# Attention stage reworked from one head at a time to pairs of heads, with doubled turned-probability and output buffers

A Trainium2 kernel in raw Bass, reviewed for correctness before it was run.

## The reference

~~~python
import jax
import jax.numpy as jnp
from jax import lax
import numpy as np
D_MODEL = 1024
BATCH = 1
SEQ = 1024
DEPTH = 1
MIX_W = D_MODEL
M_HEADS = 4
M_HEAD_DIM = MIX_W // (2 * M_HEADS)
M_W = M_HEADS * M_HEAD_DIM
M_CHUNK = 128
CONV_K = 5
N_GATE = 4 * M_HEADS
A_HEADS = 4
A_V_DIM = (MIX_W - M_W) // A_HEADS
A_NOPE = A_V_DIM
A_ROPE = A_NOPE // 2
A_W = A_HEADS * A_V_DIM
Q_LORA = 3 * D_MODEL // 8
KV_LORA = D_MODEL // 4
ROPE_BASE = 10000.0
Q_BLOCK = 128
N_GROUPS = 4
EXP_PER_GROUP = 8
N_EXPERTS = N_GROUPS * EXP_PER_GROUP
TOP_K = 2
D_EXPERT = D_MODEL // 2
MOE_BLOCK = 128
POS_OFFSET_MAX = 1024
LN_EPS = 1e-5
RMS_EPS = 1e-6
IN_SIZES = (M_W, M_W, M_W, M_W, N_GATE, Q_LORA, KV_LORA, A_ROPE)
N_IN = 4 * M_W + N_GATE + Q_LORA + KV_LORA + A_ROPE
kernel_name = 'hymba_mlstm_mla_hmoe_deepnorm_encoder'
def _split_points(sizes):
    pts, acc = [], 0
    for s in sizes[:-1]:
        acc += s
        pts.append(acc)
    return pts
def _layernorm(x):
    xf = x.astype(jnp.float32)
    mu = jnp.mean(xf, -1, keepdims=True)
    var = jnp.mean(jnp.square(xf - mu), -1, keepdims=True)
    return (xf - mu) * lax.rsqrt(var + LN_EPS)
def _post_ln(z, g, b):
    return (_layernorm(z) * g.astype(jnp.float32) + b.astype(jnp.float32)).astype(z.dtype)
def _rmsnorm(x, g):
    xf = x.astype(jnp.float32)
    y = xf * lax.rsqrt(jnp.mean(jnp.square(xf), -1, keepdims=True) + RMS_EPS)
    return (y * g.astype(jnp.float32)).astype(x.dtype)
def _rope_tables(positions):
    half = A_ROPE // 2
    inv = ROPE_BASE ** (-jnp.arange(half, dtype=jnp.float32) / half)
    ang = positions.astype(jnp.float32)[..., None] * inv
    return jnp.cos(ang), jnp.sin(ang)
def _rope(x, cos, sin):
    xf = x.astype(jnp.float32)
    x1, x2 = jnp.split(xf, 2, axis=-1)
    return jnp.concatenate([x1 * cos - x2 * sin, x2 * cos + x1 * sin], -1).astype(x.dtype)
def _mlstm_scan(q, k, v, i_pre, f_pre):
    B, H, S, dk = q.shape
    dv = v.shape[-1]
    L = M_CHUNK
    nc = S // L
    f32 = jnp.float32
    def chunks(t):
        return jnp.moveaxis(t.reshape((B, H, nc, L) + t.shape[3:]), 2, 0)
    qc, kc, vc = chunks(q.astype(f32)), chunks(k.astype(f32)), chunks(v.astype(f32))
    ic = chunks(i_pre.astype(f32))
    lfc = chunks(jax.nn.log_sigmoid(f_pre.astype(f32)))
    past_mask = jnp.tril(jnp.ones((L, L), dtype=bool))
    def step(carry, inp):
        c_mat, n_vec, m_prev = carry
        qb, kb, vb, ib, lfb = inp
        b = jnp.cumsum(lfb, axis=-1)
        d_log = b[..., :, None] - b[..., None, :] + ib[..., None, :]
        d_log = jnp.where(past_mask, d_log, -jnp.inf)
        inter = b + m_prev[..., None]
        m_t = jnp.maximum(inter, jnp.max(d_log, -1))
        w = jnp.exp(d_log - m_t[..., None])
        s = jnp.einsum('bhtd,bhsd->bhts', qb, kb) * w
        a = jnp.exp(inter - m_t)
        num = a[..., None] * jnp.einsum('bhtd,bhde->bhte', qb, c_mat) + jnp.einsum('bhts,bhse->bhte', s, vb)
        den = a * jnp.einsum('bhtd,bhd->bht', qb, n_vec) + jnp.sum(s, -1)
        h = num / jnp.maximum(jnp.abs(den), jnp.exp(-m_t))[..., None]
        b_end = b[..., -1]
        g = b_end[..., None] - b + ib
        m_new = jnp.maximum(b_end + m_prev, jnp.max(g, -1))
        wg = jnp.exp(g - m_new[..., None])
        decay = jnp.exp(b_end + m_prev - m_new)
        kw = kb * wg[..., None]
        c_new = decay[..., None, None] * c_mat + jnp.einsum('bhsd,bhse->bhde', kw, vb)
        n_new = decay[..., None] * n_vec + jnp.sum(kw, axis=2)
        return (c_new, n_new, m_new), h
    init = (jnp.zeros((B, H, dk, dv), f32), jnp.zeros((B, H, dk), f32), jnp.zeros((B, H), f32))
    _, h = lax.scan(step, init, (qc, kc, vc, ic, lfc))
    return jnp.moveaxis(h, 0, 2).reshape(B, H, S, dv)
def _block_attention(q_nope, q_rope, k_nope, k_rope, v):
    B, S, H, _ = q_nope.shape
    dv = v.shape[-1]
    nb = S // Q_BLOCK
    scale = (A_NOPE + A_ROPE) ** -0.5
    def to_blocks(t):
        return jnp.swapaxes(t.reshape((B, nb, Q_BLOCK) + t.shape[2:]), 0, 1)
    def attend(blk):
        qn, qr = blk
        s = jnp.einsum('bqhd,bkhd->bhqk', qn, k_nope) + jnp.einsum('bqhr,bkr->bhqk', qr, k_rope)
        p = jax.nn.softmax(s.astype(jnp.float32) * scale, axis=-1)
        return jnp.einsum('bhqk,bkhd->bqhd', p.astype(v.dtype), v)
    out = lax.map(attend, (to_blocks(q_nope), to_blocks(q_rope)))
    return jnp.swapaxes(out, 0, 1).reshape(B, S, H * dv)
def _mixer(u, cos, sin, w_in, conv_w, conv_b, gate_b, mh_norm_g, q_norm_g, kv_norm_g,
           w_uq, w_ukv, attn_norm_g, w_out):
    B, S, _ = u.shape
    dt = u.dtype
    proj = u @ w_in
    qm, km, vm, om, gates, cq, ckv, kr = jnp.split(proj, _split_points(IN_SIZES), axis=-1)
    qk = jnp.concatenate([qm, km], -1)
    qk = lax.conv_general_dilated(qk, conv_w[:, None, :], window_strides=(1,),
                                  padding=[(CONV_K // 2, CONV_K // 2)],
                                  dimension_numbers=('NWC', 'WIO', 'NWC'),
                                  feature_group_count=2 * M_W) + conv_b
    qm, km = jnp.split(jax.nn.silu(qk), 2, axis=-1)
    def heads(t):
        return t.reshape(B, S, M_HEADS, M_HEAD_DIM).transpose(0, 2, 1, 3)
    q = heads(qm) * (M_HEAD_DIM ** -0.5)
    k = heads(km)
    v = heads(vm)
    g = gates.astype(jnp.float32).reshape(B, S, 4, M_HEADS) + gate_b.astype(jnp.float32)
    i_fw, f_fw, i_bw, f_bw = g.transpose(2, 0, 3, 1)
    h_fw = _mlstm_scan(q, k, v, i_fw, f_fw)
    flip = lambda t: jnp.flip(t, axis=2)
    h_bw = flip(_mlstm_scan(flip(q), flip(k), flip(v), flip(i_bw), flip(f_bw)))
    h = (h_fw + h_bw).transpose(0, 2, 1, 3)
    mu = jnp.mean(h, -1, keepdims=True)
    var = jnp.mean(jnp.square(h - mu), -1, keepdims=True)
    h = (h - mu) * lax.rsqrt(var + LN_EPS) * mh_norm_g.astype(jnp.float32).reshape(M_HEADS, M_HEAD_DIM)
    h_m = (jax.nn.sigmoid(om.astype(jnp.float32)) * h.reshape(B, S, M_W)).astype(dt)
    cq = _rmsnorm(cq, q_norm_g)
    qa = (cq @ w_uq).reshape(B, S, A_HEADS, A_NOPE + A_ROPE)
    q_nope, q_rope = qa[..., :A_NOPE], qa[..., A_NOPE:]
    q_rope = _rope(q_rope, cos[:, :, None, :], sin[:, :, None, :])
    ckv = _rmsnorm(ckv, kv_norm_g)
    kv = (ckv @ w_ukv).reshape(B, S, A_HEADS, A_NOPE + A_V_DIM)
    k_nope, v_a = kv[..., :A_NOPE], kv[..., A_NOPE:]
    k_rope = _rope(kr, cos, sin)
    o_a = _block_attention(q_nope, q_rope, k_nope, k_rope, v_a)
    h_a = _rmsnorm(o_a, attn_norm_g)
    return jnp.concatenate([h_m, h_a], -1) @ w_out
def _hier_moe(u, w_rg, b_rg, w_re, b_re, w_gate, w_up, w_down):
    B, S, D = u.shape
    dt = u.dtype
    T = B * S
    A = T * TOP_K
    f32 = jnp.float32
    xt = u.reshape(T, D)
    g_logits = (xt @ w_rg).astype(f32) + b_rg.astype(f32)
    g_prob = jax.nn.softmax(g_logits, -1)
    _, g_idx = lax.top_k(g_logits, 1)
    g_w = jnp.take_along_axis(g_prob, g_idx, axis=1)
    e_logits = ((xt @ w_re).astype(f32) + b_re.astype(f32)).reshape(T, N_GROUPS, EXP_PER_GROUP)
    e_in = jnp.take_along_axis(e_logits, g_idx[:, :, None], axis=1)[:, 0]
    top_v, top_i = lax.top_k(e_in, TOP_K)
    w_pair = jax.nn.softmax(top_v, -1) * g_w
    eid = (g_idx * EXP_PER_GROUP + top_i).reshape(A)
    tok = jnp.repeat(jnp.arange(T, dtype=jnp.int32), TOP_K)
    wts = w_pair.reshape(A)
    order = jnp.argsort(eid)
    se, stok, sw = eid[order], tok[order], wts[order]
    counts = jnp.bincount(eid, length=N_EXPERTS)
    starts = jnp.cumsum(counts) - counts
    pcounts = (counts + MOE_BLOCK - 1) // MOE_BLOCK * MOE_BLOCK
    pends = jnp.cumsum(pcounts)
    pstarts = pends - pcounts
    dest = pstarts[se] + (jnp.arange(A) - starts[se])
    n_slots = A + N_EXPERTS * MOE_BLOCK
    n_blocks = n_slots // MOE_BLOCK
    slot_tok = jnp.full((n_slots,), T, jnp.int32).at[dest].set(stok)
    slot_w = jnp.zeros((n_slots,), f32).at[dest].set(sw)
    x_pad = jnp.concatenate([xt, jnp.zeros((1, D), dt)], 0)
    xbuf = x_pad[slot_tok].reshape(n_blocks, MOE_BLOCK, D)
    block_e = jnp.minimum(jnp.searchsorted(pends, jnp.arange(n_blocks) * MOE_BLOCK, side='right'),
                          N_EXPERTS - 1)
    def run_block(args):
        xb, e = args
        hdn = jax.nn.silu(xb @ w_gate[e]) * (xb @ w_up[e])
        return hdn @ w_down[e]
    out = lax.map(run_block, (xbuf, block_e)).reshape(n_slots, D)
    y = jnp.zeros((T + 1, D), dt).at[slot_tok].add(out * slot_w[:, None].astype(dt))[:T]
    return y.reshape(B, S, D)
def setup_inputs(seed: int = 0) -> dict:
    key = jax.random.key(seed)
    ks = iter(jax.random.split(key, 48))
    f32 = jnp.float32
    L, D = DEPTH, D_MODEL
    beta = (8.0 * DEPTH) ** -0.25
    def nrm(shape, scale):
        return scale * jax.random.normal(next(ks), shape, f32)
    x = nrm((BATCH, SEQ, D), 1.0)
    c = nrm((BATCH, D), 1.0)
    positions = (jnp.arange(SEQ, dtype=jnp.int32)[None, :]
                 + jax.random.randint(next(ks), (BATCH, 1), 0, POS_OFFSET_MAX, dtype=jnp.int32))
    fb = jnp.linspace(3.0, 6.0, M_HEADS, dtype=f32)
    zb = jnp.zeros((M_HEADS,), f32)
    gate_base = jnp.stack([zb, fb, zb, fb])
    return {
        'x': x,
        'c': c,
        'positions': positions,
        'w_ada': nrm((L, D, 6 * D), 0.5 * D ** -0.5),
        'b_ada': nrm((L, 6 * D), 0.02),
        'w_in': nrm((L, D, N_IN), D ** -0.5),
        'conv_w': nrm((L, CONV_K, 2 * M_W), CONV_K ** -0.5),
        'conv_b': nrm((L, 2 * M_W), 0.02),
        'gate_b': gate_base[None] + nrm((L, 4, M_HEADS), 0.1),
        'mh_norm_g': 1.0 + nrm((L, M_W), 0.02),
        'q_norm_g': 1.0 + nrm((L, Q_LORA), 0.02),
        'kv_norm_g': 1.0 + nrm((L, KV_LORA), 0.02),
        'w_uq': nrm((L, Q_LORA, A_HEADS * (A_NOPE + A_ROPE)), Q_LORA ** -0.5),
        'w_ukv': nrm((L, KV_LORA, A_HEADS * (A_NOPE + A_V_DIM)), KV_LORA ** -0.5),
        'attn_norm_g': 1.0 + nrm((L, A_W), 0.02),
        'w_out': nrm((L, MIX_W, D), beta * MIX_W ** -0.5),
        'ln1_g': 1.0 + nrm((L, D), 0.02),
        'ln1_b': nrm((L, D), 0.02),
        'w_rg': nrm((L, D, N_GROUPS), D ** -0.5),
        'b_rg': nrm((L, N_GROUPS), 0.01),
        'w_re': nrm((L, D, N_EXPERTS), D ** -0.5),
        'b_re': nrm((L, N_EXPERTS), 0.01),
        'w_gate': nrm((L, N_EXPERTS, D, D_EXPERT), D ** -0.5),
        'w_up': nrm((L, N_EXPERTS, D, D_EXPERT), D ** -0.5),
        'w_down': nrm((L, N_EXPERTS, D_EXPERT, D), beta * D_EXPERT ** -0.5),
        'ln2_g': 1.0 + nrm((L, D), 0.02),
        'ln2_b': nrm((L, D), 0.02),
    }
def reference(x, c, positions, w_ada, b_ada, w_in, conv_w, conv_b, gate_b, mh_norm_g,
              q_norm_g, kv_norm_g, w_uq, w_ukv, attn_norm_g, w_out, ln1_g, ln1_b,
              w_rg, b_rg, w_re, b_re, w_gate, w_up, w_down, ln2_g, ln2_b):
    dt = x.dtype
    alpha = (2.0 * DEPTH) ** 0.25
    cos, sin = _rope_tables(positions)
    c_act = jax.nn.silu(c)
    for l in range(DEPTH):
        mod = c_act @ w_ada[l] + b_ada[l]
        sh1, sc1, g1, sh2, sc2, g2 = jnp.split(mod, 6, axis=-1)
        u = (_layernorm(x) * (1.0 + sc1[:, None, :]) + sh1[:, None, :]).astype(dt)
        y = _mixer(u, cos, sin, w_in[l], conv_w[l], conv_b[l], gate_b[l], mh_norm_g[l],
                   q_norm_g[l], kv_norm_g[l], w_uq[l], w_ukv[l], attn_norm_g[l], w_out[l])
        x = _post_ln(alpha * x + (1.0 + g1[:, None, :]) * y, ln1_g[l], ln1_b[l])
        u = (_layernorm(x) * (1.0 + sc2[:, None, :]) + sh2[:, None, :]).astype(dt)
        y = _hier_moe(u, w_rg[l], b_rg[l], w_re[l], b_re[l], w_gate[l], w_up[l], w_down[l])
        x = _post_ln(alpha * x + (1.0 + g2[:, None, :]) * y, ln2_g[l], ln2_b[l])
    return x
_drawn_inputs = setup_inputs
def setup_inputs(seed=0):
    import zlib
    import numpy as np
    out = dict(_drawn_inputs(seed))
    spreads = {}
    factors = {'conv_b': 8.0,
     'mh_norm_g': 22.0,
     'q_norm_g': 8.0,
     'kv_norm_g': 4.097,
     'attn_norm_g': 14.253,
     'b_rg': 8.0,
     'b_re': 5.828,
     'ln2_g': 7.73,
     'ln2_b': 7.83}
    for name, (base, spread) in spreads.items():
        noise = np.random.default_rng([zlib.crc32(name.encode()), seed]).standard_normal(out[name].shape)
        drawn = base * np.exp(spread * noise) if base else spread * noise
        out[name] = jnp.asarray(drawn.astype(out[name].dtype))
    for name, factor in factors.items():
        out[name] = (out[name] * factor).astype(out[name].dtype)
    return out
~~~

## The kernel before

This version passed the check below.

Parts that the change does not touch are left out, as marked.

~~~python
from contextlib import ExitStack
import numpy as np
import concourse.bass as bass
from concourse import mybir
F32 = mybir.dt.float32
I32 = mybir.dt.int32
ALU = mybir.AluOpType
ACT = mybir.ActivationFunctionType
AX = mybir.AxisListType.X
P = 128
D = 1024
T = 1024
TT = T // P
KD = D // P
H = 4
HD = 128
QL, KVL, RO = 384, 256, 64
NTOK = 1744
E, EG, NG = 32, 8, 4
FE = 512
KF = FE // P
NB = (2 * T + E * (P - 1)) // P + 1
LN_EPS, RMS_EPS = 1e-5, 1e-6
ALPHA = 2.0 ** 0.25
QSCALE = HD ** -0.5
ASCALE = (HD + RO) ** -0.5
BIG = 1e30
EARLY = 2 * D // 512
GATED = 4
LATE = 4 * D // 512 - GATED
OOB = 4096
C_ID, C_UFW, C_UBW, C_E127, C_E0, C_ONE, C_MFW, C_MBW, C_US = (i * P for i in range(9))
C_SEL = 9 * P
C_IM99 = C_SEL + H * P
C_INV = C_IM99 + 32
C_IOTA = C_INV + 32
C_END = C_IOTA + NB
# ... lines 38 to 55 left out
class Chain:
    def __init__(self, eng, sem):
        self.eng, self.sem, self.n, self.off = eng, sem, 0, 0
    def link(self, ins):
        ins.then_inc(self.sem, 1)
        self.n += 1
        self.eng.wait_ge(self.sem, self.off + self.n if self.n else self.off)
    def enter(self, i, per):
        self.base, self.per = self.n, per
        self.off = i * per
# ... lines 66 to 69 left out
class Kernel:
# ... lines 71 to 75 left out
    def sb(self, name, shape, dt=F32, ctx=None):
        return (ctx or self.ctx).enter_context(self.nc.sbuf_tensor(name, shape, dt))
    def sem(self, name):
        self.live.append(self.nc.alloc_semaphore(name=name))
# ... lines 80 to 84 left out
    def scratch_dram(self):
        d = lambda n, s, dt=F32: self.nc.dram_tensor(n, s, dt, kind="Internal").ap()
# ... lines 87 to 90 left out
    def build(self):
        nc = self.nc
        with self.ctx:
            self.ps = self.ctx.enter_context(nc.psum_tensor("ps", [P, 8, 512], F32))
# ... lines 95 to 184 left out
    def project_tokens(self):
# ... lines 186 to 197 left out
        with ExitStack() as x, nc.Block() as block:
# ... lines 199 to 213 left out
            def _(pool):
                nc.gpsimd.memset(self.vaug[:, :, :, HD:HD + 1], 1.0).then_inc(s_one, 1)
            @block.vector
            def _(dve):
# ... lines 218 to 257 left out
            def _(act):
# ... lines 259 to 262 left out
                def std(t):
                    act.wait_ge(s_var, t + 1)
                    nc.scalar.activation(ve[:, 1:2], ve[:, 0:1], ACT.Sqrt).then_inc(s_std, 1)
                def turned(t, j):
                    act.wait_ge(s_tr, t + 1)
                    act.wait_ge(s_g[3], t + 1)
                    nc.scalar.copy(uTt[:, j].rearrange("p k t -> p (k t)"), ps[:, 0:2, :].rearrange("p a b -> p (a b)")).then_inc(s_uT, 1)
                    nc.scalar.copy(self.uT[:, :, bass.ds(t * P, P)],
                                   ps[:, 0:2, :].rearrange("p a (b t) -> p (a b) t", t=P)).then_inc(s_uTf, 1)
# ... lines 272 to 296 left out
            def _(pe):
                pe.sem_inc(s_g[3], 2)
                pe.wait_ge(s_wt, 16 * KD)
                def turn(t, j, i):
                    pe.wait_ge(s_u[j], i + 1)
                    pe.wait_ge(s_uTf, t + 2)
# ... lines 303 to 325 left out
    def project_channels(self):
# ... lines 327 to 335 left out
        with ExitStack() as x, nc.Block() as block:
# ... lines 337 to 348 left out
            MAGIC = 12582912.0
            TWO_PI_HI = 6.28125
            TWO_PI_LO = float(2 * np.pi - 6.28125)
# ... lines 352 to 377 left out
            def _(act):
# ... lines 379 to 388 left out
                with act.Fori(0, 4) as i:
                    for j in range(2):
                        act.wait_ge(s_mm[j], i + 2)
                        act.wait_ge(s_cv[j], i + 1)
                        nc.scalar.copy(raw[:, j, 2:T + 2], ps[:, 2 * j:2 * j + 2, :].rearrange("p a b -> p (a b)")).then_inc(s_raw[j], 1)
                        act.wait_ge(s_cv[j], i + 2)
                        nc.scalar.activation(self.qkT[:, bass.ds(i * 2 + j, 1), :], acc[:, j:j + 1, :], ACT.Silu).then_inc(s_act[j], 1)
# ... lines 396 to 448 left out
    def mlstm_gates(self, up):
# ... lines 450 to 465 left out
        with ExitStack() as x, nc.Block() as block:
# ... lines 467 to 532 left out
            def _(act):
                def late(n):
                    act.wait_ge(s_late, n + 1)
                    nc.scalar.activation(modf[:, (EARLY + n) * 512:(EARLY + n + 1) * 512], ps[:, 7, :], ACT.Identity,
                                         bias=0.0 if (EARLY + n) // 2 == 3 else 1.0).then_inc(s_lcp, 1)
                act.wait_ge(s_nf, 1)
                nc.scalar.activation(flat(nf[:]), flat(nf[:]), ACT.Exp).then_inc(s_e, 1)
                act.wait_ge(s_e, 1)
                nc.scalar.activation(flat(nf[:]), flat(nf[:]), ACT.Ln, bias=1.0).then_inc(s_l, 1)
                for n in range(3):
                    late(n)
                act.wait_ge(s_mb, 1)
                nc.scalar.activation(flat(self.emm[:]), flat(mcol[:, 0]), ACT.Exp, scale=-1.0).then_inc(s_fin, 1)
                for n in range(3, GATED):
                    late(n)
                act.wait_ge(s_f, 1)
                nc.scalar.activation(flat(self.wg[:]), flat(self.wg[:]), ACT.Exp).then_inc(s_fin, 1)
                nc.scalar.activation(flat(self.dec[:]), flat(self.dec[:]), ACT.Exp).then_inc(s_fin, 1)
            @block.tensor
            def _(pe):
# ... lines 553 to 595 left out
    def mlstm(self, up):
        nc, ps = self.nc, self.ps
        N = ("kc", "mb", "sc", "kt", "mask", "z", "w", "y", "a", "p", "q", "kw", "o", "cm", "cn", "h")
        S = {n: [self.sem(f"ml_{n}{d}") for d in range(2)] for n in N}
        s_v, s_c0 = self.sem("ml_dve"), self.sem("ml_state0")
        self.hdir = self.uT[:].rearrange("p (d a) (c n) -> p d (a c) n", d=2, c=2)
        with ExitStack() as x, nc.Block() as block:
# ... lines 603 to 609 left out
            def _(act):
                a = nc.scalar
                with act.Fori(0, TT) as i:
                    for d in range(2):
                        c = chunk(i, d)
                        act.wait_ge(S["kt"][d], i + 1)
                        a.copy(kc[:, d], self.qkT[:, 4:8, bass.ds(c * P, P)]).then_inc(S["kc"][d], 1)
                    for d in range(2):
                        act.wait_ge(S["z"][d], i + 1)
                        act.wait_ge(S["p"][d], i + 1)
                        a.activation(w[:, d], mm_[:, d], ACT.Exp).then_inc(S["w"][d], 1)
                        act.wait_ge(S["y"][d], i + 2)
                        a.activation(ab[:, d], ab[:, d], ACT.Exp).then_inc(S["a"][d], 1)
            @block.tensor
            def _(pe):
# ... lines 625 to 666 left out
            def _(dve):
# ... lines 668 to 679 left out
                with dve.Fori(0, TT) as i:
# ... lines 681 to 698 left out
                    for d in range(2):
# ... lines 700 to 707 left out
                        v.tensor_tensor(self.hdir[:, d, bass.ds(c, 1), :].rearrange("p a (b h e) -> p (a b) h e", b=2, h=2),
                                        po[:, :, :, 0:HD], den4.to_broadcast([P, 2, 2, HD]), ALU.mult).then_inc(S["h"][d], 1)
                        dve.wait_ge(S["cm"][d], i + 2)
                        pc = ps[:, 5:7, 0:2 * hn].rearrange("p b (h e) -> p b h e", h=2)
# ... lines 712 to 716 left out
    def mlstm_norm(self):
# ... lines 718 to 720 left out
        G = TT * H
# ... lines 722 to 725 left out
        with ExitStack() as x, nc.Block() as block:
# ... lines 727 to 757 left out
            def _(pool):
                pool.wait_ge(s_g, 16)
                pool.wait_ge(s_sig, 1)
                nc.gpsimd.tensor_tensor(self.hm[:], self.hm[:], g[:].unsqueeze(1).to_broadcast([P, TT, H * HD]), ALU.mult).then_inc(s_gm, 1)
            @block.scalar
            def _(act):
# ... lines 764 to 777 left out
            def _(dve):
# ... lines 779 to 785 left out
                ch.link(v.tensor_reduce(sm[:], sqv, AX, ALU.add))
                v.tensor_scalar(sm[:], sm[:], 1.0 / HD, LN_EPS, ALU.mult, ALU.add).then_inc(s_var, 1)
                dve.wait_ge(s_std, 1)
                ch.link(v.reciprocal(sm[:], sm[:]))
# ... lines 790 to 797 left out
    def latent_projections(self, at):
# ... lines 799 to 808 left out
        NL = QL // P + KVL // P
        with ExitStack() as x, nc.Block() as block:
            wof, nq, nkv = self.wo[:].rearrange("p k n -> p (k n)"), QL // P * H * (HD + RO), KVL // P * H * 2 * HD
            wq = wof[:, 0:nq].rearrange("p (k n) -> p k n", k=QL // P)
            wkv = wof[:, nq:nq + nkv].rearrange("p (k n) -> p k n", k=KVL // P)
            gg = self.sb("lat_g", [P, NL], ctx=x)
            tn = self.sb("lat_tile", [P, QL + KVL + 2 * RO], ctx=x)
            cT = self.sb("latT", [P, 2, NL, P], ctx=x)
            qr = self.sb("qr_tile", [P, H, RO], ctx=x)
            tmp = self.sb("qr_tmp", [P, H, 32], ctx=x)
            @block.sync
# ... lines 820 to 830 left out
            def _(dve):
                v = nc.vector
                ch = Chain(dve, s_v)
                for s in (s_kne, s_qrot):
                    dve.sem_inc(s, 1)
                def norm(t):
                    dve.wait_ge(s_tr, t + 1)
                    ch.link(v.tensor_tensor(tn[:, 0:QL].unsqueeze(1), self.cq[:, bass.ds(t, 1), :],
                                            self.rlat[:, 0, bass.ds(t, 1)].unsqueeze(2).to_broadcast([P, 1, QL]), ALU.mult))
                    v.tensor_tensor(tn[:, QL:QL + KVL].unsqueeze(1), self.ckv[:, bass.ds(t, 1), :],
                                    self.rlat[:, 1, bass.ds(t, 1)].unsqueeze(2).to_broadcast([P, 1, KVL]), ALU.mult).then_inc(s_n, 1)
                def rotate(t):
                    dve.wait_ge(s_kn, t + 1)
                    v.tensor_copy(self.knT[:, :, bass.ds(t * P, P)], ps[:, 3, :].rearrange("p (h t) -> p h t", h=H)).then_inc(s_kne, 1)
                    dve.wait_ge(s_qr, t + 1)
                    dve.wait_ge(s_qrt, t + 1)
                    pq = ps[:, 4, 0:H * RO].rearrange("p (h e) -> p h e", h=H)
                    x1, x2 = pq[:, :, 0:32], pq[:, :, 32:64]
                    sn = self.tab[:, 0, bass.ds(t, 1), :].to_broadcast([P, H, 32])
# ... lines 850 to 857 left out
                with dve.Fori(0, TT // 2 - 1) as i:
                    ch.enter(i, 12)
                    for j in range(2):
                        norm(i * 2 + j + 1)
# ... lines 862 to 867 left out
            def _(act):
                a = nc.scalar
                for s in (s_qne, s_vae, s_tre, s_qrte):
                    act.sem_inc(s, 1)
                act.wait_ge(s_gg, 32)
                def key_tile(t):
                    act.wait_ge(s_tr, t + 1)
                    a.copy(tn[:, QL + KVL:].rearrange("p (a b c) -> p a b c", a=1, b=2), self.kr2[:, bass.ds(t, 1)]).then_inc(s_kr, 1)
                def turned(t, j):
                    act.wait_ge(s_tr, t + 2)
                    for l in range(NL):
                        op = a.mul(cT[:, j, l, :], ps[:, l // 4, (l % 4) * P:(l % 4 + 1) * P], gg[:, l:l + 1])
                    op.then_inc(s_cT, 1)
                    a.copy(self.krT[:, bass.ds(t * P, P)], ps[:, NL // 4, (NL % 4) * P:(NL % 4 + 1) * P]).then_inc(s_tre, 1)
                def copies(t):
                    act.wait_ge(s_qn, t + 1)
                    a.copy(self.qnT[:, bass.ds(t, 1)], ps[:, 2, :].rearrange("p (a h t) -> p a h t", a=1, h=H)).then_inc(s_qne, 1)
                    act.wait_ge(s_va, t + 1)
                    a.copy(self.va[:, bass.ds(t, 1), :], ps[:, 5, :].rearrange("p (a n) -> p a n", a=1)).then_inc(s_vae, 1)
                    act.wait_ge(s_qrt, t + 2)
                    a.copy(self.qrT[:, bass.ds(t, 1)], ps[:, 6, 0:2 * P].rearrange("p (a b t) -> p a b t", a=1, b=2)).then_inc(s_qrte, 1)
                key_tile(0)
                turned(0, 0)
                with act.Fori(0, TT // 2 - 1) as i:
                    for j in range(2):
                        key_tile(i * 2 + j + 1)
                        turned(i * 2 + j + 1, 1 - j)
                        copies(i * 2 + j)
                key_tile(TT - 1)
                turned(TT - 1, 1)
                copies(TT - 2)
                copies(TT - 1)
            @block.tensor
            def _(pe):
                m_ = nc.tensor
                ident = self.c(C_ID)
                pe.sem_inc(s_tr, 1)
                pe.sem_inc(s_qrt, 1)
                pe.wait_ge(s_w, 32)
                nq = QL // P
                def turn(t):
                    pe.wait_ge(s_n, t + 1)
                    pe.wait_ge(s_kr, t + 1)
                    pe.wait_ge(s_tre, t + 1)
                    for j in range(NL + 1):
                        m = m_.transpose(ps[:, j // 4, (j % 4) * P:(j % 4 + 1) * P], tn[:, j * P:(j + 1) * P], ident)
                    m.then_inc(s_tr, 1)
                def products1(t, j):
                    pe.wait_ge(s_cT, t + 1)
                    pe.wait_ge(s_qrot, t + 1)
                    for k in range(nq):
                        m = m_.matmul(ps[:, 4, 0:H * RO], cT[:, j, k, :], wq[:, k, :].rearrange("p (h e) -> p h e", h=H)[:, :, HD:],
                                      start=k == 0, stop=k == nq - 1)
                    m.then_inc(s_qr, 1)
                    pe.wait_ge(s_kne, t + 1)
                    for h in range(H):
                        for k in range(KVL // P):
                            m = m_.matmul(ps[:, 3, h * P:(h + 1) * P], wkv[:, k, h * 256:h * 256 + P], cT[:, j, nq + k, :],
                                          start=k == 0, stop=k == KVL // P - 1)
                    m.then_inc(s_kn, 1)
                def products2(t, j):
                    pe.wait_ge(s_qne, t + 1)
                    for h in range(H):
                        for k in range(nq):
                            m = m_.matmul(ps[:, 2, h * P:(h + 1) * P], wq[:, k, h * 192:h * 192 + P], cT[:, j, k, :],
                                          start=k == 0, stop=k == nq - 1)
                    m.then_inc(s_qn, 1)
                    pe.wait_ge(s_vae, t + 1)
                    for k in range(KVL // P):
                        m = m_.matmul(ps[:, 5, :], cT[:, j, nq + k, :], wkv[:, k, :].rearrange("p (h e) -> p h e", h=H)[:, :, HD:],
                                      start=k == 0, stop=k == KVL // P - 1)
                    m.then_inc(s_va, 1)
                    pe.wait_ge(s_qrot, t + 2)
                    pe.wait_ge(s_qrte, t + 1)
                    for pair in range(2):
                        m = m_.transpose(ps[:, 6, pair * P:(pair + 1) * P], qr[:, 2 * pair:2 * pair + 2, :].rearrange("p h e -> p (h e)"), ident)
                    m.then_inc(s_qrt, 1)
                turn(0)
                with pe.Fori(0, TT // 2 - 1) as i:
                    for j in range(2):
                        products1(i * 2 + j, j)
                        turn(i * 2 + j + 1)
                        products2(i * 2 + j, j)
                products1(TT - 2, 0)
                turn(TT - 1)
                products2(TT - 2, 0)
                products1(TT - 1, 1)
                products2(TT - 1, 1)
    def attend(self):
        nc, ps = self.nc, self.ps
        s_q, s_S, s_nm, s_p, s_t, s_td, s_ta, s_o, s_oe, s_v, s_mx = (self.sem(n) for n in (
            "q_tile", "scores", "neg_max", "probs", "probs_turned", "pT_dve", "pT_act", "attn_out", "attn_copied", "att_dve", "maxed"))
        with ExitStack() as x, nc.Block() as block:
            qs = self.sb("qs_tile", [P, H, P], ctx=x)
            qrs = self.sb("qrs_tile", [P, 2, P], ctx=x)
            pb = self.sb("probs", [P, 2, T], ctx=x)
            pT = self.sb("probsT", [P, TT, P], ctx=x)
            mx = self.sb("mx", [P, 2], ctx=x)
            nm = self.sb("nm", [P, 2], ctx=x)
            rs = self.sb("rs", [P, 2], ctx=x)
            ri = self.sb("ri", [P, 2], ctx=x)
            @block.sync
            def _(sp):
                sp.dma_start(self.wo[:], self.i["w_out"].rearrange("(k p) n -> p k n", p=P)).then_inc(self.s_wo, 16)
            @block.tensor
            def _(pe):
                m_ = nc.tensor
                def scores(h):
                    b = 2 * (h % 2)
                    lo = RO * (h % 2)
                    for half in range(2):
                        sl = slice(half * 512, half * 512 + 512)
                        m_.matmul(ps[:, b + half, :], qs[:, h, :], self.knT[:, h, sl], start=True, stop=False)
                        m = m_.matmul(ps[:, b + half, :], qrs[lo:lo + RO, h // 2, :], self.krT[lo:lo + RO, sl], start=False, stop=True)
                    m.then_inc(s_S, 1)
                pe.wait_ge(s_q, 1)
                scores(0)
                scores(1)
                with pe.Fori(0, TT) as t:
                    for h in range(H):
                        n = t * H + h
                        pe.wait_ge(s_p, n + 1)
                        for k in range(TT):
                            m = m_.transpose(ps[:, 4 + k // 4, (k % 4) * P:(k % 4 + 1) * P], pb[:, h % 2, k * P:(k + 1) * P], self.c(C_ID))
                        m.then_inc(s_t, 1)
                        if h == H - 2:
                            pe.wait_ge(s_q, t + 2)
                        scores((h + 2) % H)
                        pe.wait_ge(s_td, n + 1)
                        pe.wait_ge(s_ta, n + 1)
                        pe.wait_ge(s_oe, n + 1)
                        for k in range(TT):
                            m = m_.matmul(ps[:, 6, 0:HD], pT[:, k, :], self.va[:, k, h * HD:(h + 1) * HD], start=k == 0, stop=k == TT - 1)
                        m.then_inc(s_o, 1)
            @block.scalar
            def _(act):
                a = nc.scalar
                a.copy(qs[:], self.qnT[:, 0])
                a.copy(qrs[:], self.qrT[:, 0]).then_inc(s_q, 1)
                with act.Fori(0, TT) as t:
                    for h in range(H):
                        n = t * H + h
                        act.wait_ge(s_nm, n + 1)
                        a.activation(pb[:, h % 2, :], ps[:, 2 * (h % 2):2 * (h % 2) + 2, :].rearrange("p a b -> p (a b)"), ACT.Exp,
                                     bias=nm[:, h % 2:h % 2 + 1], scale=ASCALE, accum_out=rs[:, h % 2:h % 2 + 1]).then_inc(s_p, 1)
                        if h == H - 2:
                            act.wait_ge(s_S, n + 2)
                            a.copy(qs[:], self.qnT[:, bass.ds(t + 1, 1)].rearrange("p a h t -> p (a h) t"))
                            a.copy(qrs[:], self.qrT[:, bass.ds(t + 1, 1)].rearrange("p a h t -> p (a h) t")).then_inc(s_q, 1)
                        act.wait_ge(s_t, n + 1)
                        a.copy(pT[:, 4:8, :], ps[:, 5, :].rearrange("p (k t) -> p k t", k=4)).then_inc(s_ta, 1)
            @block.vector
            def _(dve):
                v = nc.vector
                ch = Chain(dve, s_v)
                dve.sem_inc(s_oe, 1)
                def maximum(n, j):
                    dve.wait_ge(s_S, n + 1)
                    ch.link(v.tensor_reduce(mx[:, j:j + 1], ps[:, 2 * j:2 * j + 2, :].rearrange("p a b -> p (a b)"), AX, ALU.max))
                    v.tensor_scalar_mul(nm[:, j:j + 1], mx[:, j:j + 1], -ASCALE).then_inc(s_nm, 1)
                maximum(0, 0)
                with dve.Fori(0, TT) as t:
                    ch.enter(t, 2 * H)
                    for h in range(H):
                        n = t * H + h
                        j = h % 2
                        dve.wait_ge(s_t, n + 1)
                        v.tensor_copy(pT[:, 0:4, :], ps[:, 4, :].rearrange("p (k t) -> p k t", k=4)).then_inc(s_td, 1)
                        maximum(n + 1, 1 - j)
                        ch.link(v.reciprocal(ri[:, j:j + 1], rs[:, j:j + 1]))
                        dve.wait_ge(s_o, n + 1)
                        v.tensor_scalar(self.oa[:, bass.ds(t, 1), h * HD:(h + 1) * HD], ps[:, 6, 0:HD].unsqueeze(1), ri[:, j:j + 1], None,
                                        ALU.mult).then_inc(s_oe, 1)
                    ch.leave(TT)
    def output_projection(self):
        nc, ps, mod = self.nc, self.ps, self.mod
        s_x, s_w, s_row, s_v, s_osq, s_oms, s_ostd, s_oan = (self.sem(n) for n in (
            "x_all_loaded", "w_router_loaded", "rows_loaded", "op_dve", "oa_squared", "oa_var", "oa_std", "oa_normed"))
        s_hc, s_ht, s_hT, s_y, s_ye = (self.sem(n) for n in ("h_tile", "h_turned", "hT_ready", "y_product", "y_read"))
        s_v1, s_s1, s_v2, s_s2, s_u, s_ut, s_uT, s_l, s_le, s_st = (self.sem(n) for n in (
            "varA", "stdA", "varB", "stdB", "u2_ready", "u2_turned", "u2T_ready", "logits_product", "logits_copied", "u2_stored"))
        s_x1, s_x1st = self.sem("x1_ready"), self.sem("x1_stored")
        with ExitStack() as x, nc.Block() as block:
            sb = lambda n, s: self.sb(n, s, ctx=x)
            x1 = sb("x1", [P, TT, D])
            wo = self.wo
            wr = sb("w_router", [P, KD, NG + E])
            ag = sb("attn_g", [P, H * HD])
            g1 = sb("ln1_g", [P, D])
            b1 = sb("ln1_b", [P, D])
            ro = sb("oa_rstd", [P, TT])
            hT = sb("hT", [P, KD, P])
            z = sb("z", [P, D])
            u2 = sb("u2", [P, D])
            uT = sb("u2T", [P, KD, P])
            oc = sb("oc", [P, 1])
            st, mv, ve = sb("stB", [P, 2, 6]), sb("mvB", [P, 2]), sb("veB", [P, 2])
            hc = sb("h_cat", [P, D])
            sqh = sb("oa_sq", [P, H * HD])
            @block.sync
            def _(sp):
                sp.dma_start(ag[:], self.i["attn_norm_g"].partition_broadcast(P)).then_inc(s_row, 16)
                sp.dma_start(g1[:], self.i["ln1_g"].partition_broadcast(P)).then_inc(s_row, 16)
                sp.dma_start(b1[:], self.i["ln1_b"].partition_broadcast(P)).then_inc(s_row, 16)
                sp.dma_start(x1[:], self.i["x"].rearrange("(t p) d -> p t d", p=P)).then_inc(s_x, 16)
                with nc.allow_non_contiguous_dma("narrow router weights"):
                    sp.dma_start(wr[:, :, 0:NG], self.i["w_rg"].rearrange("(k p) n -> p k n", p=P)).then_inc(s_w, 16)
                    sp.dma_start(wr[:, :, NG:], self.i["w_re"].rearrange("(k p) n -> p k n", p=P)).then_inc(s_w, 16)
                sp.sem_inc(s_st, 16)
                with sp.Fori(0, TT) as t:
                    sp.wait_ge(s_x1, t + 1)
                    sp.dma_start(self.x1d.rearrange("(t p) d -> t p d", p=P)[bass.ds(t, 1)].rearrange("a p d -> p (a d)"),
                                 x1[:, bass.ds(t, 1), :].rearrange("p a d -> p (a d)")).then_inc(s_x1st, 16)
                    sp.wait_ge(s_u, t + 1)
                    sp.dma_start(self.u2d.rearrange("(t p) d -> t p d", p=P)[bass.ds(t, 1)].rearrange("a p d -> p (a d)"), u2[:]).then_inc(s_st, 16)
                sp.wait_ge(s_st, 16 * TT + 16)
                sp.wait_ge(s_x1st, 16 * TT)
            @block.scalar
            def _(act):
                a = nc.scalar
                for t in range(TT):
                    a.activation(sqh[:], self.oa[:, t, :], ACT.Square, accum_out=ro[:, t:t + 1]).then_inc(s_osq, 1)
                    act.wait_ge(s_osq, t + 1)
                act.wait_ge(s_oms, 1)
                a.activation(ro[:], ro[:], ACT.Sqrt).then_inc(s_ostd, 1)
                def side_by_side(t, first=False):
                    if not first:
                        act.wait_ge(s_ht, t)
                    act.wait_ge(s_oan, t + 1)
                    a.copy(hc[:, 0:512].rearrange("p (a n) -> p a n", a=1), self.hm[:, bass.ds(t, 1), :])
                    a.copy(hc[:, 512:].rearrange("p (a n) -> p a n", a=1), self.oa[:, bass.ds(t, 1), :]).then_inc(s_hc, 1)
                def turned(t):
                    act.wait_ge(s_ht, t + 1)
                    a.copy(hT[:].rearrange("p k t -> p (k t)"), ps[:, 0:2, :].rearrange("p a b -> p (a b)")).then_inc(s_hT, 1)
                def std1(t):
                    act.wait_ge(s_v1, t + 1)
                    a.activation(ve[:, 1:2], ve[:, 0:1], ACT.Sqrt).then_inc(s_s1, 1)
                def back(t):
                    act.wait_ge(s_v2, t + 1)
                    a.activation(ve[:, 1:2], ve[:, 0:1], ACT.Sqrt).then_inc(s_s2, 1)
                    act.wait_ge(s_ut, t + 1)
                    a.copy(uT[:].rearrange("p k t -> p (k t)"), ps[:, 4:6, :].rearrange("p a b -> p (a b)")).then_inc(s_uT, 1)
                    act.wait_ge(s_l, t + 1)
                    a.copy(self.lg[:, bass.ds(t, 1), :], ps[:, 6, 0:NG + E].rearrange("p (a n) -> p a n", a=1)).then_inc(s_le, 1)
                side_by_side(0, first=True)
                turned(0)
                side_by_side(1)
                with act.Fori(0, TT - 2) as t:
                    std1(t)
                    turned(t + 1)
                    side_by_side(t + 2)
                    back(t)
                std1(TT - 2)
                turned(TT - 1)
                back(TT - 2)
                std1(TT - 1)
                back(TT - 1)
            @block.tensor
            def _(pe):
                m_ = nc.tensor
                ident = self.c(C_ID)
                def front(t, first=False):
                    pe.wait_ge(s_hc, t + 1)
                    if not first:
                        pe.wait_ge(s_hT, t)
                    for k in range(KD):
                        m = m_.transpose(ps[:, k // 4, (k % 4) * P:(k % 4 + 1) * P], hc[:, k * P:(k + 1) * P], ident)
                    m.then_inc(s_ht, 1)
                    pe.wait_ge(s_hT, t + 1)
                    if not first:
                        pe.wait_ge(s_ye, t)
                    for half in range(2):
                        for k in range(KD):
                            m = m_.matmul(ps[:, 2 + half, :], hT[:, k, :], wo[:, k, half * 512:half * 512 + 512], start=k == 0, stop=k == KD - 1)
                    m.then_inc(s_y, 1)
                def back(t):
                    pe.wait_ge(s_u, t + 1)
                    pe.wait_ge(s_le, t + 1)
                    for k in range(KD):
                        m = m_.transpose(ps[:, 4 + k // 4, (k % 4) * P:(k % 4 + 1) * P], u2[:, k * P:(k + 1) * P], ident)
                    m.then_inc(s_ut, 1)
                    pe.wait_ge(s_uT, t + 1)
                    for k in range(KD):
                        m = m_.matmul(ps[:, 6, 0:NG + E], uT[:, k, :], wr[:, k, :], start=k == 0, stop=k == KD - 1)
                    m.then_inc(s_l, 1)
                pe.sem_inc(s_le, 1)
                pe.wait_ge(self.s_wo, 16)
                front(0, first=True)
                pe.wait_ge(s_w, 32)
                with pe.Fori(0, TT - 1) as t:
# ... lines 1158 to 1161 left out
            def _(dve):
                v = nc.vector
                ch = Chain(dve, s_v)
                dve.wait_ge(s_osq, TT)
                v.tensor_scalar(ro[:], ro[:], 1.0 / (H * HD), RMS_EPS, ALU.mult, ALU.add).then_inc(s_oms, 1)
                dve.wait_ge(s_ostd, 1)
                ch.link(v.reciprocal(ro[:], ro[:]))
                dve.wait_ge(s_row, 48)
                for t in range(TT):
                    v.scalar_tensor_tensor(out=self.oa[:, t, :], in0=self.oa[:, t, :], scalar=ro[:, t:t + 1], in1=ag[:], op0=ALU.mult, op1=ALU.mult).then_inc(s_oan, 1)
                dve.wait_ge(s_x, 16)
                one = lambda ap: ap.unsqueeze(1)
                def normed(src, s_var, s_std, t, gain, shift, out, free=None):
                    ch.link(v.bn_stats(st[:, 0, :], src[:, 0:512]))
                    ch.link(v.bn_stats(st[:, 1, :], src[:, 512:1024]))
# ... lines 1177 to 1179 left out
                    dve.wait_ge(s_std, t + 1)
                    ch.link(v.reciprocal(ve[:, 1:2], ve[:, 1:2]))
                    ch.link(v.scalar_tensor_tensor(out=z[:], in0=src, scalar=mv[:, 0:1], in1=gain, op0=ALU.subtract, op1=ALU.mult))
                    if free:
                        free()
                    return v.scalar_tensor_tensor(out=out, in0=z[:], scalar=ve[:, 1:2], in1=shift, op0=ALU.mult, op1=ALU.add)
                with dve.Fori(0, TT) as t:
                    ch.enter(t, 12)
                    dve.wait_ge(s_y, t + 1)
                    v.tensor_tensor(z[:], ps[:, 2:4, :].rearrange("p a b -> p (a b)"), mod[:, 2, :], ALU.mult).then_inc(s_ye, 1)
# ... lines 1190 to 1200 left out
    def routing(self, ctx):
# ... lines 1202 to 1209 left out
        with ExitStack() as x, nc.Block() as block:
# ... lines 1211 to 1216 left out
            A = sb("assigned", [P, TT, E])
# ... lines 1218 to 1240 left out
            def _(pool):
# ... lines 1242 to 1247 left out
                for k in range(2):
                    for t in range(TT):
                        g.indirect_dma_start(out=self.slotmap, out_offset=bass.IndirectOffsetOnAxis(ap=posi[:, k, t:t + 1], axis=0),
                                             in_=ids[:, k, t:t + 1], in_offset=None).then_inc(s_sc, 16)
            @block.scalar
            def _(act):
                act.wait_ge(s_d, 1)
                nc.scalar.activation(gx[:, 1], gx[:, 1], ACT.Exp).then_inc(s_e, 1)
                act.wait_ge(s_d2, 1)
                nc.scalar.activation(eg[:], eg[:], ACT.Exp).then_inc(s_e2, 1)
            @block.tensor
            def _(pe):
# ... lines 1260 to 1335 left out
    def experts(self):
# ... lines 1337 to 1345 left out
        with ExitStack() as x, nc.Block() as block:
# ... lines 1347 to 1378 left out
            def _(pool):
# ... lines 1380 to 1382 left out
                def gather(b):
                    g.indirect_dma_start(out=xg[:], out_offset=None, in_=self.u2d,
                                         in_offset=bass.IndirectOffsetOnAxis(ap=self.tok[:, b:b + 1], axis=0),
                                         bounds_check=tok_end, oob_is_err=False).then_inc(s_xg, 16)
                def scatter(b):
                    pool.wait_ge(s_yd, b + 2)
                    pool.wait_ge(s_ya, b + 2)
                    g.indirect_dma_start(out=self.ybuf, out_offset=bass.IndirectOffsetOnAxis(ap=self.asg[:, b:b + 1], axis=0),
                                         in_=ys[:], in_offset=None, bounds_check=asg_end, oob_is_err=False).then_inc(s_out, 16)
                    pool.wait_ge(s_out, 16 * (b + 1))
                    pool.sem_inc(s_yfree, 1)
# ... lines 1394 to 1405 left out
            def _(pe):
                m_ = nc.tensor
                ident = self.c(C_ID)
                def turn():
                    for k in range(KD):
                        m = m_.transpose(ps[:, k // 4, (k % 4) * P:(k % 4 + 1) * P], xg[:, k * P:(k + 1) * P], ident)
# ... lines 1412 to 1448 left out
            def _(act):
# ... lines 1450 to 1453 left out
                act.wait_ge(s_xt, 1)
                a.copy(xT[:].rearrange("p k t -> p (k t)"), ps[:, 0:2, :].rearrange("p a b -> p (a b)")).then_inc(s_xT, 1)
                with act.Fori(0, NB) as b:
                    with act.If(b < n):
# ... lines 1458 to 1460 left out
                        act.wait_ge(s_xt, b + 2)
                        a.copy(xT[:].rearrange("p k t -> p (k t)"), ps[:, 0:2, :].rearrange("p a b -> p (a b)")).then_inc(s_xT, 1)
                        act.wait_ge(s_Y, b + 2)
                        act.wait_ge(s_yfree, b + 1)
                        a.copy(ys[:, 512:], ps[:, 6, :]).then_inc(s_ya, 1)
                act.wait_ge(s_yfree, n + 1)
                a.copy(sg[:, 0:1], ys[:, 0:1])
# ... lines 1468 to 1484 left out
    def combine(self):
        nc, mod = self.nc, self.mod
        B = 4
# ... lines 1488 to 1493 left out
        with ExitStack() as x, nc.Block() as block:
# ... lines 1495 to 1499 left out
            def normed(act, t):
                act.wait_ge(s_fac, t + 1)
                nc.scalar.activation(z[:, t % B], z[:, t % B], ACT.Identity, bias=ve[:, t % 2, 2:3], scale=ve[:, t % 2, 1:2]).then_inc(s_nrm, 1)
            @block.sync
            def _(sp):
# ... lines 1505 to 1509 left out
                for t in range(TT):
                    if t + B < TT:
                        sp.wait_ge(s_sum, t + 1)
                        load(t + B)
                    sp.wait_ge(s_o, t + 1)
                    sp.dma_start(self.out[t * P:(t + 1) * P, :], z[:, t % B, :]).then_inc(s_st[t % B], 16)
                for j in range(B):
# ... lines 1517 to 1532 left out
            def _(dve):
# ... lines 1534 to 1551 left out
                def gained(t):
                    dve.wait_ge(s_nrm, t + 1)
                    ch.link(v.tensor_tensor(z[:, t % B], z[:, t % B], g2[:], ALU.mult))
                    v.tensor_tensor(z[:, t % B], z[:, t % B], b2[:], ALU.add).then_inc(s_o, 1)
                dve.wait_ge(self.s_again, 48)
                rows(0)
# ... lines 1558 to 1561 left out
SHAPES = {
# ... lines 1563 to 1567 left out
def kernel(**inputs):
# ... lines 1569 to 1573 left out
    ins = {n[3:]: nc.dram_tensor(n, a.shape, mybir.dt.from_np(a.dtype), kind="ExternalInput").ap() for n, a in arrays.items()}
    out = nc.dram_tensor("out_rows", (T, D), F32, kind="ExternalOutput").ap()
# ... lines 1576 to 1579 left out
~~~

## The change

The attention loop now handles heads in pairs. The tensor engine computes both heads' scores in one go into banks 0–3, placing the two 64-row rope products side by side so that they use different row groups. Transposed probabilities get one buffer per head of the pair and the outputs get banks 6 and 7, so score products, copies and output products can overlap. The vector engine takes one reciprocal per pair, and `s_S` now counts pairs of scores.

~~~diff
--- before.py
+++ after.py
@@ -954,15 +954,15 @@
                 products1(TT - 1, 1)
                 products2(TT - 1, 1)
     def attend(self):
         nc, ps = self.nc, self.ps
-        s_q, s_S, s_nm, s_p, s_t, s_td, s_ta, s_o, s_oe, s_v, s_mx = (self.sem(n) for n in (
-            "q_tile", "scores", "neg_max", "probs", "probs_turned", "pT_dve", "pT_act", "attn_out", "attn_copied", "att_dve", "maxed"))
+        s_q, s_S, s_nm, s_p, s_t, s_td, s_ta, s_o, s_oe, s_v = (self.sem(n) for n in (
+            "q_tile", "pair_scores", "neg_max", "probs", "probs_turned", "pT_dve", "pT_act", "attn_out", "attn_copied", "att_dve"))
         with ExitStack() as x, nc.Block() as block:
             qs = self.sb("qs_tile", [P, H, P], ctx=x)
             qrs = self.sb("qrs_tile", [P, 2, P], ctx=x)
             pb = self.sb("probs", [P, 2, T], ctx=x)
-            pT = self.sb("probsT", [P, TT, P], ctx=x)
+            pT = self.sb("probsT", [P, 2, TT, P], ctx=x)
             mx = self.sb("mx", [P, 2], ctx=x)
             nm = self.sb("nm", [P, 2], ctx=x)
             rs = self.sb("rs", [P, 2], ctx=x)
             ri = self.sb("ri", [P, 2], ctx=x)
@@ -971,74 +971,100 @@
                 sp.dma_start(self.wo[:], self.i["w_out"].rearrange("(k p) n -> p k n", p=P)).then_inc(self.s_wo, 16)
             @block.tensor
             def _(pe):
                 m_ = nc.tensor
-                def scores(h):
-                    b = 2 * (h % 2)
-                    lo = RO * (h % 2)
+                def scores(g):
+                    for j in range(2):
+                        for half in range(2):
+                            sl = slice(half * 512, half * 512 + 512)
+                            m_.matmul(ps[:, 2 * j + half, :], qs[:, 2 * g + j, :], self.knT[:, 2 * g + j, sl], start=True, stop=False)
                     for half in range(2):
                         sl = slice(half * 512, half * 512 + 512)
-                        m_.matmul(ps[:, b + half, :], qs[:, h, :], self.knT[:, h, sl], start=True, stop=False)
-                        m = m_.matmul(ps[:, b + half, :], qrs[lo:lo + RO, h // 2, :], self.krT[lo:lo + RO, sl], start=False, stop=True)
+                        for j in range(2):
+                            lo = RO * j
+                            m = m_.matmul(ps[:, 2 * j + half, :], qrs[lo:lo + RO, g, :], self.krT[lo:lo + RO, sl], start=False, stop=True)
                     m.then_inc(s_S, 1)
+                def turn(j):
+                    for k in range(TT):
+                        m = m_.transpose(ps[:, 4 + k // 4, (k % 4) * P:(k % 4 + 1) * P], pb[:, j, k * P:(k + 1) * P], self.c(C_ID))
+                    m.then_inc(s_t, 1)
+                def out(n, h):
+                    j = h % 2
+                    pe.wait_ge(s_td, n + 1)
+                    pe.wait_ge(s_ta, n + 1)
+                    pe.wait_ge(s_oe, n + 1)
+                    for k in range(TT):
+                        m = m_.matmul(ps[:, 6 + j, 0:HD], pT[:, j, k, :], self.va[:, k, h * HD:(h + 1) * HD], start=k == 0, stop=k == TT - 1)
+                    m.then_inc(s_o, 1)
                 pe.wait_ge(s_q, 1)
                 scores(0)
-                scores(1)
                 with pe.Fori(0, TT) as t:
-                    for h in range(H):
-                        n = t * H + h
+                    for g in range(2):
+                        n = t * H + 2 * g
                         pe.wait_ge(s_p, n + 1)
-                        for k in range(TT):
-                            m = m_.transpose(ps[:, 4 + k // 4, (k % 4) * P:(k % 4 + 1) * P], pb[:, h % 2, k * P:(k + 1) * P], self.c(C_ID))
-                        m.then_inc(s_t, 1)
-                        if h == H - 2:
+                        turn(0)
+                        if g == 1:
                             pe.wait_ge(s_q, t + 2)
-                        scores((h + 2) % H)
-                        pe.wait_ge(s_td, n + 1)
-                        pe.wait_ge(s_ta, n + 1)
-                        pe.wait_ge(s_oe, n + 1)
-                        for k in range(TT):
-                            m = m_.matmul(ps[:, 6, 0:HD], pT[:, k, :], self.va[:, k, h * HD:(h + 1) * HD], start=k == 0, stop=k == TT - 1)
-                        m.then_inc(s_o, 1)
+                        pe.wait_ge(s_p, n + 2)
+                        scores(1 - g)
+                        out(n, 2 * g)
+                        turn(1)
+                        out(n + 1, 2 * g + 1)
             @block.scalar
             def _(act):
                 a = nc.scalar
                 a.copy(qs[:], self.qnT[:, 0])
                 a.copy(qrs[:], self.qrT[:, 0]).then_inc(s_q, 1)
+                def exponent(n, j):
+                    act.wait_ge(s_nm, n + 1)
+                    a.activation(pb[:, j, :], ps[:, 2 * j:2 * j + 2, :].rearrange("p a b -> p (a b)"), ACT.Exp,
+                                 bias=nm[:, j:j + 1], scale=ASCALE, accum_out=rs[:, j:j + 1]).then_inc(s_p, 1)
+                def turned(n, j):
+                    act.wait_ge(s_t, n + 1)
+                    a.copy(pT[:, j, 4:8, :], ps[:, 5, :].rearrange("p (k t) -> p k t", k=4)).then_inc(s_ta, 1)
                 with act.Fori(0, TT) as t:
-                    for h in range(H):
-                        n = t * H + h
-                        act.wait_ge(s_nm, n + 1)
-                        a.activation(pb[:, h % 2, :], ps[:, 2 * (h % 2):2 * (h % 2) + 2, :].rearrange("p a b -> p (a b)"), ACT.Exp,
-                                     bias=nm[:, h % 2:h % 2 + 1], scale=ASCALE, accum_out=rs[:, h % 2:h % 2 + 1]).then_inc(s_p, 1)
-                        if h == H - 2:
-                            act.wait_ge(s_S, n + 2)
+                    for g in range(2):
+                        n = t * H + 2 * g
+                        exponent(n, 0)
+                        exponent(n + 1, 1)
+                        turned(n, 0)
+                        if g == 0:
+                            act.wait_ge(s_S, t * 2 + 2)
                             a.copy(qs[:], self.qnT[:, bass.ds(t + 1, 1)].rearrange("p a h t -> p (a h) t"))
                             a.copy(qrs[:], self.qrT[:, bass.ds(t + 1, 1)].rearrange("p a h t -> p (a h) t")).then_inc(s_q, 1)
-                        act.wait_ge(s_t, n + 1)
-                        a.copy(pT[:, 4:8, :], ps[:, 5, :].rearrange("p (k t) -> p k t", k=4)).then_inc(s_ta, 1)
+                        turned(n + 1, 1)
             @block.vector
             def _(dve):
                 v = nc.vector
                 ch = Chain(dve, s_v)
-                dve.sem_inc(s_oe, 1)
-                def maximum(n, j):
-                    dve.wait_ge(s_S, n + 1)
+                dve.sem_inc(s_oe, 2)
+                def maximum(j):
                     ch.link(v.tensor_reduce(mx[:, j:j + 1], ps[:, 2 * j:2 * j + 2, :].rearrange("p a b -> p (a b)"), AX, ALU.max))
                     v.tensor_scalar_mul(nm[:, j:j + 1], mx[:, j:j + 1], -ASCALE).then_inc(s_nm, 1)
-                maximum(0, 0)
+                def turned(n, j):
+                    dve.wait_ge(s_t, n + 1)
+                    v.tensor_copy(pT[:, j, 0:4, :], ps[:, 4, :].rearrange("p (k t) -> p k t", k=4)).then_inc(s_td, 1)
+                def out(n, t, h):
+                    j = h % 2
+                    dve.wait_ge(s_o, n + 1)
+                    v.tensor_scalar(self.oa[:, bass.ds(t, 1), h * HD:(h + 1) * HD], ps[:, 6 + j, 0:HD].unsqueeze(1), ri[:, j:j + 1], None,
+                                    ALU.mult).then_inc(s_oe, 1)
+                dve.wait_ge(s_S, 1)
+                maximum(0)
+                maximum(1)
                 with dve.Fori(0, TT) as t:
-                    ch.enter(t, 2 * H)
-                    for h in range(H):
-                        n = t * H + h
-                        j = h % 2
-                        dve.wait_ge(s_t, n + 1)
-                        v.tensor_copy(pT[:, 0:4, :], ps[:, 4, :].rearrange("p (k t) -> p k t", k=4)).then_inc(s_td, 1)
-                        maximum(n + 1, 1 - j)
-                        ch.link(v.reciprocal(ri[:, j:j + 1], rs[:, j:j + 1]))
-                        dve.wait_ge(s_o, n + 1)
-                        v.tensor_scalar(self.oa[:, bass.ds(t, 1), h * HD:(h + 1) * HD], ps[:, 6, 0:HD].unsqueeze(1), ri[:, j:j + 1], None,
-                                        ALU.mult).then_inc(s_oe, 1)
+                    ch.enter(t, 3 * 2)
+                    for g in range(2):
+                        n = t * H + 2 * g
+                        turned(n, 0)
+                        dve.wait_ge(s_p, n + 2)
+                        ch.link(v.reciprocal(ri[:], rs[:]))
+                        dve.wait_ge(s_S, t * 2 + g + 2)
+                        maximum(0)
+                        maximum(1)
+                        out(n, t, 2 * g)
+                        turned(n + 1, 1)
+                        out(n + 1, t, 2 * g + 1)
                     ch.leave(TT)
     def output_projection(self):
         nc, ps, mod = self.nc, self.ps, self.mod
         s_x, s_w, s_row, s_v, s_osq, s_oms, s_ostd, s_oan = (self.sem(n) for n in (
~~~

## The check

The check is the build for the chip, then a run in the instruction-level simulator with its race detector on. The run must end, and the outputs must be finite and agree with the reference within bounds. The ways it can end:

A. it passes
B. a data race: two accesses to the same memory (SBUF, PSUM or DRAM) that nothing orders, a PSUM bank conflict among them
C. a semaphore race: a wait that different increments can meet, or an increment or clear that is not ordered with a wait and can change what the wait sees
D. deadlock or hang: instructions wait on each other for ever, whether the build finds the cycle, the simulator stops, or the run times out
E. NaN or inf turns up in an output or on the way
F. wrong values: finite, but they differ from the reference by more than the check allows
G. a read of memory that was never written or still holds another tile's data, or an access out of bounds
H. the build refuses the kernel: no space, an operand or instruction that the hardware rules do not allow, or a check of the builder such as low-precision accumulation
I. the chip stops the program with an error

## The review, before the run

**Score banks 0–3.** `scores(1 - g)` overwrites all four banks. It follows `pe.wait_ge(s_p, n + 2)`, so both exponentials of the current pair are done. Each exponential waited for `s_nm`, which follows the linked `tensor_reduce`, so the maxima are done as well. The four open accumulation groups sit in four different banks, so no `start=True` clears another group's bits. Adjacent rope products at rows 0–63 and 64–127 write different banks (0/2, then 1/3).

**`s_S` counts.** The prologue gives 1, trip t with g=0 gives 2t+2, and g=1 gives 2t+3. The vector engine waits for `t * 2 + g + 2`, which matches. The scalar engine waits for `t * 2 + 2` before it replaces `qs` and `qrs`. That is `scores(1)` of tile t, the last reader of that tile. `s_q` then reaches t+2, which the tensor engine awaits at g=1. The read of tile 8 in the last trip was already there, and heads 0 and 1 of it were already multiplied.

**Banks 4 and 5.** `turn(1)` comes after `out(n)`, which waited for `s_td` and `s_ta` at n+1. The next `turn(0)` comes after `out(n + 1)`, which waited for n+2. Safe.

**`pb`.** Slot 0 is rewritten by the exponential n+2. It needs `s_nm` n+3, given after the vector engine waited for `s_t` n+1. Slot 1 is rewritten after the scalar engine's own wait for `s_t` n+2 in `turned(n + 1, 1)`. `s_nm` alone would not cover slot 1.

**`pT`.** Slot j is rewritten for n+2 after `s_t` n+3. That increment comes from a transpose issued after `out(n)` on the same in-order engine. The old version relied on the same argument.

**Banks 6 and 7.** `sem_inc(s_oe, 2)` with the wait for n+1 means that outputs 0 to n-2 were read. Output n-2 is the previous user of the bank. At n=0 and n=1 the initial 2 suffices.

**`rs`, `nm`, `mx`.** The reciprocal waits for `s_p` n+2. The next exponentials need `s_nm` values given after that linked reciprocal. The maxima rewrite `nm` and `mx` after the same `s_p` wait. Safe.

**Chain.** Each half trip has one reciprocal and two maxima, so six links per trip, equal to `ch.enter(t, 3 * 2)`. The two prologue links are in the base.

**Deadlock.** For pair n, `turn(0)` needs only exponential n, and `scores` needs exponential n+1 and, at g=1, a query copy made at g=0. `out(n)` needs the first two copies. `turn(1)` then releases the second copies and `out(n + 1)`. The scalar engine's `s_S` wait lies after the copy that `out(n)` needs. No cycle.

**Least trust: `ri`.** `v.reciprocal(ri[:], rs[:])` rewrites both columns, while the previous pair's two `out` calls read them as pointer scalars. The old code alternated columns, and an intervening `s_o` wait implied the old read was finished. Here the last `s_o` value awaited proves only outputs up to n-3, and `s_t` n+1 and `s_p` n+2 add nothing. Only program order on the vector engine separates these reads from the write.

This is a write after a read on one in-order engine. The hazard the Trainium skill measures on VectorE ("VectorE: DVE Perf Modes") is a read after a write. `output_projection` seems to rely on the same order: a trip ends by reading `z`, and the next writes `z` after only an `s_y` wait in the lines shown. That supports it, though hidden lines could hold another wait. A strict detector would report `ri`.

**Space.** `pT` grows by 4 KiB per partition. The full allocation is not shown, so a refusal is possible but unlikely.

**Indices and numerics.** `qrs[lo:lo + RO, g, :]` equals the old `h // 2` indexing. The arithmetic is unchanged.

A 0.66, B 0.18, C 0.02, D 0.02, E 0.01, F 0.03, G 0.02, H 0.05, I 0.01

Forecast: A.

## The result

The version failed with a data race.

~~~text
RaceCondition: Single-core race (core 0)
WRITE(ri) without proper synchronization with prior op READ(ri) which is DVE instruction #486, but this WRITE is only synchronized with DVE instructions through #485.
Prior Instruction I-2562 : DVE TensorScalarPtr out=[dt.float32@attn_rows_set:R[DVE_tmp_2560][[4096, 128], [1, 128]]] in=[dt.float32@ps_set+3584:[[4096, 128], [1, 128]], dt.float32@ri_set+1:[[2, 128], [1, 1]]] op0=AluOpType.mult reverse0=False op1=AluOpType.bypass reverse1=False apply_transpose=False is_tensor_scalar_addr=False is_scalar_tensor_tensor=False is_tensor_tensor_scan=False negate_second_output=False  update:S[attn_copied]++1
Current Instruction I-2570 : DVE Reciprocal wait:S[probs]>=R[DVE_tmp_2567] out=[dt.float32@ri_set:[[2, 128], [1, 2]]] in=[dt.float32@rs_set:[[2, 128], [1, 2]]]  update:S[att_dve]++1
~~~

## The repair

A later version passed the same check. Against the failing version:

~~~diff
--- before.py
+++ after.py
@@ -1050,18 +1050,19 @@
                                     ALU.mult).then_inc(s_oe, 1)
                 dve.wait_ge(s_S, 1)
                 maximum(0)
                 maximum(1)
                 with dve.Fori(0, TT) as t:
                     ch.enter(t, 3 * 2)
                     for g in range(2):
                         n = t * H + 2 * g
                         turned(n, 0)
+                        dve.wait_ge(s_oe, n + 2)
                         dve.wait_ge(s_p, n + 2)
                         ch.link(v.reciprocal(ri[:], rs[:]))
                         dve.wait_ge(s_S, t * 2 + g + 2)
                         maximum(0)
                         maximum(1)
                         out(n, t, 2 * g)
                         turned(n + 1, 1)
                         out(n + 1, t, 2 * g + 1)
                     ch.leave(TT)
~~~

## Why

The fault lies between two lines of the vector engine's loop. `out(n + 1, t, 2 * g + 1)` ends a half trip. Its `tensor_scalar` reads `ri[:, j:j+1]` with j = 1 as a pointer scalar. The next half trip then runs `ch.link(v.reciprocal(ri[:], rs[:]))`, which writes both columns of `ri`. No wait between the two is reached only after that read has completed.

The message names this pair. The prior instruction reads `ri_set+1`, the second column, and `ps_set+3584`. Since 3584 = 7 × 512, that is bank 7, which only odd heads use. The current instruction writes `ri_set` over `[1, 2]`, so both columns.

Why ordering stops one instruction short can be counted. Let the reciprocal belong to pair n, so the reads at risk are those of outputs n-2 and n-1.

- Before output n-1 the vector engine waits for `s_o` n. The tensor engine raises it after its own waits for `s_td` n and `s_oe` n.
- `s_td` n comes from the copy in `turned` for n-1. In vector order this copy follows output n-2 and precedes output n-1. It therefore covers the read of column 0, but not that of column 1.
- `s_oe` starts at 2, so the value n proves only outputs up to n-3.
- `s_t` n+1 comes from a transpose that the tensor engine issues after the same waits. It adds nothing about output n-1.
- `s_p` n+2 follows `s_nm` n+2, which the vector engine gave before output n-2. It adds nothing either.
- `Chain` does not help. `link` waits after its own instruction, and the `tensor_scalar` in `out` increments `s_oe`, not the chain's semaphore.

This agrees with a read at #486 and a write "only synchronized with DVE instructions through #485". The message does not name #485; the count suggests the copy. Pair 0 has no earlier read, so the hazard can first arise at the second half of the first trip. The message does not give the trip.

The older version was safe because `reciprocal` wrote one column, `ri[:, j:j+1]`. The last read of that column was output n-2, and the `s_o` wait of output n-1 already implied that it had finished. Writing the pair at once brought the last read one output closer, past what the waits prove. Loosening `s_oe` from 1 to 2 is not the cause: with 1, the value awaited would have reached output n-2, still not n-1.

The repair is one line, `dve.wait_ge(s_oe, n + 2)`, placed before the reciprocal. By then n outputs have been issued, so `s_oe` reaches 2 + n exactly when all of them are complete, column 1's reader included. It cannot hang, because every increment it needs belongs to an instruction already issued on the same engine, or to the initial `sem_inc`. At n = 0 the value is already 2. It is a real ordering on the completion of the read, so it cures the race.

The bank split, `pT` doubling, `s_S` counting, the order of the scores and `ch.enter(t, 3 * 2)` are unchanged in the version that passed, so none of them had to change for the check to pass. The runs do not settle whether the values would have been right without the wait, since the race stopped the run.

## On a chip

Nothing shown settles whether a chip would do harm. The Trainium skill, "VectorE: DVE Perf Modes", measures stale data on this engine for a read after a write, and says one intervening DVE instruction removed it. This is a write after a read, and the code puts the copy of `turned(n, 0)` between the two, so harm looks unlikely, but no page measures this case.

## The review in hindsight

The review found the cause and chose another letter. It named `ri` as the place of least trust, quoted the writing line, named the `out` reads as the other side, and said "Only program order on the vector engine separates these reads from the write." It then gave B only 0.18.

The step that went wrong is "`output_projection` seems to rely on the same order". That precedent rested on lines left out, as the review admitted, so it could not carry the conclusion. It also weighed the danger by what is measured on the chip, while the check's race detector was the judge, although it said itself that a strict detector would report `ri`.

Printed code gave a hint the other way. In `output_projection` the scalar engine rewrites `sqh[:]` on every trip and runs `act.wait_ge(s_osq, t + 1)` after each one. The `ro` columns differ and the vector engine has its own wait for `s_osq`, so what that per-trip wait orders on the scalar engine is the reuse of `sqh`. Program order on one engine was not being trusted there, though for a write after a write and not for a write after a read.

There was also a counting slip. The review said the `s_o` value awaited proves "only outputs up to n-3". Through `s_td` it also covers output n-2. Only column 1 was exposed, as the tool reported.

## What to carry to other kernels

When per-item writes are merged into one write over a whole buffer, recount the distance from that write to the last reader of every column. A wait that covered a reader two items back need not cover one a single item back. Under this race detector, program order on the vector engine did not order one compute instruction's write after another's read: a wait or an explicit drain has to imply that the read has completed. A semaphore that the reader already increments can serve, as `s_oe` does here.
